# A change to a kernel

A Trainium2 kernel in raw Bass. Each change is traced through the code before it is run; then its result is given, and at the end why.

## The inputs

From the reference program:

~~~python
D_MODEL = 1024
BATCH = 1
SEQ = 512
DEPTH = 1
CHUNK = 64
HEAD_DIM = 64
D_RWKV = 512
D_ATT = 512
D_MIX = D_RWKV + D_ATT
N_RWKV_HEADS = D_RWKV // HEAD_DIM
N_ATT_HEADS = D_ATT // HEAD_DIM
LORA_W = 64
LORA_A = 64
N_LEFT_CHUNKS = 8
BAND = (N_LEFT_CHUNKS + 1) * CHUNK
REL_CLIP = 128
N_REL = CHUNK + REL_CLIP
RMS_EPS = 1e-6
GN_EPS = 64e-5
D_SHIFT = 4 * D_RWKV + LORA_W + LORA_A
D_IN = D_SHIFT + 4 * D_ATT
D_MIX_2 = D_MODEL
SSD_WIDTH = D_MIX_2 // 2
SSD_HEAD_DIM = 64
SSD_HEADS = SSD_WIDTH // SSD_HEAD_DIM
SSD_GROUPS = 2
SSD_STATE = 128
SSD_CONV = 4
SSD_CHUNK = 128
ATTN_WIDTH = D_MIX_2 // 4
ATTN_HEAD_DIM = 64
ATTN_HEADS = ATTN_WIDTH // ATTN_HEAD_DIM
ATTN_BLOCK = 128
CONV_WIDTH = D_MIX_2 - SSD_WIDTH - ATTN_WIDTH
CONV_KERNEL = 31
XBC_WIDTH = SSD_WIDTH + 2 * SSD_GROUPS * SSD_STATE
D_IN_2 = SSD_WIDTH + XBC_WIDTH + SSD_HEADS + 3 * ATTN_WIDTH + ATTN_HEADS + 2 * CONV_WIDTH
N_EXPERT_GROUPS = 4
EXPERTS_PER_GROUP = 8
TOP_K = 2
D_EXPERT = 512
def setup_inputs(seed=0):
    out = dict(first_inputs(seed))
    for name, value in second_inputs(seed + 1).items():
        if name != "x":
            out[name + "_2"] = value
    return out
def setup_inputs(seed=0):
    import zlib
    import numpy as np
    out = dict(_drawn_inputs(seed))
    spreads = {}
    factors = {'b_ada': 3.905,
     'w2': 4.417,
     'k_k': 8.0,
     'k_a': 5.31,
     'lnx_g': 4.336,
     'lnx_b': 8.0,
     'q_norm_g': 8.0,
     'k_norm_g': 8.0,
     'rel_bias': 5.151,
     'norm_mix_g_2': 6.496,
     'ssd_conv_b_2': 7.637,
     'ssd_d_2': 200.0,
     'ssd_norm_g_2': 7.919,
     'fox_f_bias_2': 3.531,
     'fox_norm_g_2': 8.0,
     'cm_conv_b_2': 8.0,
     'cm_ln_g_2': 8.0,
     'cm_ln_b_2': 8.0,
     'norm_ffn_g_2': 5.35,
     'b_router_group_2': 8.0,
     'b_router_expert_2': 8.0,
     'final_norm_g_2': 22.637}
    for name, (base, spread) in spreads.items():
        noise = np.random.default_rng([zlib.crc32(name.encode()), seed]).standard_normal(out[name].shape)
        drawn = base * np.exp(spread * noise) if base else spread * noise
        out[name] = jnp.asarray(drawn.astype(out[name].dtype))
    for name, factor in factors.items():
        out[name] = (out[name] * factor).astype(out[name].dtype)
    return out
~~~

## The kernel

This version passes the check below. Parts that the changes do not touch are left out, as marked.

~~~python
import concourse.bass as bass
from concourse import mybir
from contextlib import ExitStack
P = 128
SEQ, DM = 512, 1024
TT = SEQ // P
KD = DM // P
HD = 64
PAIRS = 4
D_RWKV = 512
N_REL = 192
REL_CLIP, REL_BACK = 128, 63
# ... lines 13 to 19 left out
COLS = [("c", KD), ("c_2", KD), ("norm_g", KD), ("norm_mix_g_2", KD), ("norm_ffn_g_2", KD),
# ... lines 21 to 23 left out
        ("fox_norm_g_2", 2), ("cm_conv_w_2", 2 * CONV_K), ("cm_conv_b_2", 2), ("cm_ln_g_2", 2),
        ("cm_ln_b_2", 2), ("dtf_bias", 1), ("ssd_a_log_2", 1)]
COL_AT, _n = {}, 0
for _name, _w in COLS:
    COL_AT[_name] = _n
    _n += _w
NCOLS = _n
def pack_columns(inputs):
    import numpy as np
    out = np.zeros((P, NCOLS), np.float32)
    for name, w in COLS:
        at = COL_AT[name]
# ... lines 36 to 60 left out
def build_program(nc, A):
    fp32, i32, u32 = mybir.dt.float32, mybir.dt.int32, mybir.dt.uint32
    ALU, ACT, AX = mybir.AluOpType, mybir.ActivationFunctionType, mybir.AxisListType
    MUL, ADD, SUB, MAX, MIN = ALU.mult, ALU.add, ALU.subtract, ALU.max, ALU.min
    V, S, G, T = nc.vector, nc.scalar, nc.gpsimd, nc.tensor
    ctx = ExitStack()
    with ctx:
        def sb(name, shape, dt=fp32):
            return ctx.enter_context(nc.sbuf_tensor(name, shape, dt))
        def sem(name):
            return ctx.enter_context(nc.semaphore(name))
        X = sb("X", [P, TT, DM])
        hT = sb("hT", [P, KD, SEQ])
        yT = sb("yT", [P, KD, SEQ])
        cols = sb("cols", [P, NCOLS])
# ... lines 76 to 84 left out
            def take(self, *shape):
                n = 1
                for d in shape:
                    n *= d
                assert self.at + n <= 36864, (self.at, n)
                a = arena[:, self.at:self.at + n]
                self.at += n
                if len(shape) == 2:
                    a = a.rearrange("p (a b) -> p a b", b=shape[1])
                elif len(shape) == 3:
                    a = a.rearrange("p (a b c) -> p a b c", b=shape[1], c=shape[2])
                return a
        def col(name, k=0):
            return cols[:, COL_AT[name] + k:COL_AT[name] + k + 1]
# ... lines 99 to 115 left out
        def plan(name, by):
            if name in held:
                b = held[name]
                free_banks[0].append(b)
            else:
                b = free_bank()
            bank_of.append(b)
            bank_before.append(last_on[b])
            last_on[b] = len(fills)
            fill_at[name] = len(fills)
            fills.append((name, by))
# ... lines 127 to 239 left out
        for t, half in OUT0:
# ... lines 241 to 284 left out
        plan(("cvar",), "act")
        plan(("st", 2), "dve")
        for i in range(4):
# ... lines 288 to 296 stand in the diff
        plan(("slots",), "dve")
        plan(("places",), "dve")
        given = {"act": {}, "dve": {}}
# ... lines 300 to 307 left out
            def done(self, ins):
                self.n += 1
                ins.then_inc(self.sem, 1)
                self.eng.wait_ge(self.sem, self.n)
        def fill(name, ahead=0):
            n = pe_next[0] + ahead
            assert fills[n][0] == name, (fills[n], name)
            if bank_before[n] is not None:
                old, by = fills[bank_before[n]]
                T.wait_ge(emptied[by], given[by][old])
            return banks[bank_of[n]]
# ... lines 319 to 327 left out
        def take(eng, name):
            eng.wait_ge(filled, fill_at[name] + 1)
            return banks[bank_of[fill_at[name]]]
# ... lines 331 to 389 left out
        s_modst, s_modld = sem("mod_stored"), sem("mod_then_decay_sums_loaded")
# ... lines 391 to 414 left out
        bias = ph2.take(8, 512)
# ... lines 416 to 460 left out
        s_m1free = sem("conv_and_fox_buffers_free")
# ... lines 462 to 473 left out
        xn = yT[:, :, :].rearrange("p k t -> p (k t)").rearrange("p (t d) -> p t d", d=DM)
# ... lines 475 to 477 left out
        CH = lambda c: slice(c * P, (c + 1) * P)
        def sp_block1(sp):
            sp.dma_start(cols[:, :], A["cols"]).then_inc(s_cols, 16)
# ... lines 481 to 511 left out
            sp.wait_ge(s_m1free, 1)
# ... lines 513 to 515 left out
        def pool_block1(eng):
# ... lines 517 to 573 left out
            def mod_cols(i, at):
                eng.dma_start(modc[i], mod_dram[at:at + DM].rearrange("(p k) -> p k", k=KD)).then_inc(s_modld, 16)
# ... lines 576 to 599 left out
            for b in range(step):
                src = bass.AP(er_dram.tensor, 127 - b, [[ERL - step, COPIES], [COPIES * ERL, 8], [1, 512]])
                eng.dma_start(bias[b::step, :, :], src).then_inc(s_biasld, 16)
# ... lines 603 to 605 left out
            done(G.memset(bias[0:64, :, 448:512], -NEG))
            eng.sem_inc(s_const, 1)
        def act_norm(i):
# ... lines 609 to 611 left out
            act.done(S.activation(rstd, ss, ACT.Ln, scale=1.0 / DM, bias=eps_rms))
            act.done(S.activation(rstd, rstd, ACT.Exp, scale=-0.5))
# ... lines 614 to 616 left out
        def act_norm_tile(i, t, junk):
            S.wait_ge(s_blk1, TT * (i - 1) + t + 1)
            act.done(S.activation(junk, X[:, t, :], ACT.Square, accum_out=ss[:, t:t + 1]))
            act.done(S.activation(rstd[:, t:t + 1], ss[:, t:t + 1], ACT.Ln, scale=1.0 / DM, bias=eps_rms))
            act.done(S.activation(rstd[:, t:t + 1], rstd[:, t:t + 1], ACT.Exp, scale=-0.5))
            S.sem_inc(s_sq_rows, 1)
        def act_hT_tile(i, t):
            bank = take(S, ("hT", i, t, 1))
            for j in range(4):
                k = 4 + j
                last = S.activation(hT[:, k, CH(t)], bank[:, CH(j)], ACT.Identity, scale=AB[i][:, k:k + 1],
                                    bias=modc[2 * i][:, k:k + 1])
# ... lines 629 to 644 left out
        def dve_hT_tile(i, t):
            bank = take(V, ("hT", i, t, 0))
            for k in range(4):
                last = V.tensor_scalar(hT[:, k, CH(t)], bank[:, CH(k)], AB[i][:, k:k + 1], modc[2 * i][:, k:k + 1], MUL, ADD)
            empty(V, "dve", last, ("hT", i, t, 0))
        def pe_hT_tile(i, t):
            T.wait_ge(s_xn, NORM0 + TT * (i - 1) + t + 1)
            for half in range(2):
                bank = fill(("hT", i, t, half))
                for j in range(4):
                    last = T.transpose(bank[:, CH(j)], xn_tiles[i - 1][t][:, 4 * half + j::KD], ident[:, :])
                full(last)
        def pe_out_part(i, t, half, bank, ks, first, last):
            for m, k in enumerate(ks):
                ins = T.matmul(bank[:, :], yT[:, k, CH(t)], w_outs[i][:, k, 512 * half:512 * half + 512],
                               start=first and not m, stop=last and m == len(ks) - 1)
            if last:
                full(ins)
# ... lines 663 to 727 left out
        def gram_low(p):
            two = []
# ... lines 730 to 739 left out
        def gram_up(p, j, i, src):
            two = [fill(("gram", p, h, j), h) for h in range(2)]
# ... lines 742 to 756 left out
        def pe_block1(eng):
# ... lines 758 to 934 left out
            def scores(p, t):
# ... lines 936 to 938 left out
                two = [fill(("score", p, t, h), h) for h in range(2)]
# ... lines 940 to 1025 left out
        def act_block1(eng):
# ... lines 1027 to 1042 left out
            for k in range(1, KD, 2):
                bank = take(S, ("hT", 0, k))
                empty(S, "act", S.activation(hT[:, k, :], bank[:, :], ACT.Identity, scale=AB[0][:, k:k + 1],
                                             bias=modc[0][:, k:k + 1]), ("hT", 0, k))
# ... lines 1047 to 1068 left out
            def decay_exp(p):
                eng.wait_ge(s_dec, p + 1)
                S.activation(t_exc, t_exc, ACT.Exp)
                S.activation(fcol[p % 2][:, 0:3], fcol[p % 2][:, 0:3], ACT.Exp)
                S.activation(t_inv, t_cum, ACT.Exp, scale=-1.0)
                act.done(S.activation(t_cum, t_cum, ACT.Exp))
                eng.sem_inc(s_exps, 1)
# ... lines 1076 to 1092 left out
            for p in range(PAIRS):
# ... lines 1094 to 1101 left out
                for i in range(2):
                    for h in range(2):
                        two = b3(take(S, ("gram", p, h, 1 + i))[:, :], 256)
# ... lines 1105 to 1173 left out
            def probs_exp(i, t):
                n = (t + 1) * P
                for h in range(2):
                    u = 2 * (i % 2) + h
                    eng.wait_ge(s_smax, 2 * i + h + 1)
                    act.done(S.activation(sc[:, u, 0:n], sc[:, u, 0:n], ACT.Exp, scale=-1.0, bias=nmx[:, u:u + 1],
# ... lines 1180 to 1191 left out
            act_sigmoid(("agate", 0), (aegs[:, 0, :], None))
            for i, (p, t) in enumerate(STEPS_A):
# ... lines 1194 to 1205 left out
                if t == 3 and p + 1 < PAIRS:
                    act_sigmoid(("agate", p + 1), (aegs[:, (p + 1) % 2, :], None))
# ... lines 1208 to 1214 left out
        def act_sigmoid(name, *tiles):
            sig_at[name] = len(sig_at) + 1
            S.wait_ge(s_sig_in, sig_at[name])
            for e, _ in tiles:
                last = S.activation(e, e, ACT.Ln)
            act.done(last)
            for e, bias in tiles:
                last = S.activation(e, e, ACT.Exp, scale=-1.0, bias=bias) if bias is not None else S.activation(e, e, ACT.Exp, scale=-1.0)
            act.done(last)
            S.sem_inc(s_sig, 1)
        def dve_clamp(name, *tiles):
            sig_clamped[0] += 1
            assert sig_at[name] == sig_clamped[0], name
            for e in tiles:
                last = V.tensor_scalar(e, e, 1.0e18, 1.0, MIN, ADD)
            dve.done(last)
            V.sem_inc(s_sig_in, 1)
        def dve_sigmoid(name):
            V.wait_ge(s_sig, sig_at[name])
# ... lines 1234 to 1247 left out
        def dve_block1(eng):
            eng.wait_ge(s_cols, 16)
            V.tensor_scalar(negw0, cols[:, COL_AT["w0"]:COL_AT["w0"] + 4], -1.0, None, MUL)
            V.tensor_scalar(nega0, cols[:, COL_AT["a0"]:COL_AT["a0"] + 4], -1.0, None, MUL)
            V.tensor_scalar(omka, cols[:, COL_AT["k_a"]:COL_AT["k_a"] + 4], -1.0, 1.0, MUL, ADD)
            V.tensor_scalar(kk1024, cols[:, COL_AT["k_k"]:COL_AT["k_k"] + 4], 1024.0, None, MUL)
            V.tensor_scalar(qneg8, col("q_norm_g"), -HD ** -0.5, None, MUL)
            eng.wait_ge(s_cact_exp, 1)
            silu_into(cact, cact, cols[:, 0:2 * KD])
# ... lines 1257 to 1266 left out
            def shift(name, item, out, mu):
                wait_emptied(eng, name)
                dve.done(V.tensor_tensor(out, raw[:, item % 2, 0:512], raw[:, item % 2, 1:513], SUB))
# ... lines 1270 to 1272 left out
            def proj_shift(p, n):
                j = PROJ_ORDER[n]
                shift(("proj", p, j), 1 + 4 * p + n, gsh[:, p % 2, :] if j == 3 else sh[:, j, :], col("mu_shift", 4 * j + p))
# ... lines 1276 to 1282 left out
            def decays(p):
                dve_sigmoid(("decay", p))
                dve.done(V.tensor_tensor_scan(t_cum, scan_mask, t_ld, 0.0, MUL, SUB))
                cum3 = b3(t_cum)
                dve.done(V.tensor_copy(midf, cum3[:, :, 63]))
                dve.done(V.tensor_tensor(cum3, cum3, midf.rearrange("p (c o) -> p c o", o=1).to_broadcast([P, TT, P]), SUB))
# ... lines 1289 to 1291 left out
            def bonus_in(p):
                dve.done(V.tensor_scalar(t_k2, t_a, col("k_a", p), omka[:, p:p + 1], MUL, ADD))
                dve.done(V.tensor_tensor(t_k2, t_k2, k_, MUL))
                dve.done(V.scalar_tensor_tensor(t_bonus[p % 2], r_, col("r_k", p), t_k2, MUL, MUL))
# ... lines 1296 to 1314 left out
            def pair_out(p):
                dve_sigmoid(("gate", p))
                dve.done(V.tensor_tensor(t_g, t_g, gsh[:, p % 2, :], MUL))
                eng.wait_ge(s_rn, SQUARE["out", p])
                dve.done(V.scalar_tensor_tensor(t_y, t_y, col("lnx_g", p), t_yn, MUL, MUL))
                dve.done(V.scalar_tensor_tensor(t_y, t_y, col("lnx_b", p), t_bonus[p % 2], ADD, ADD))
                dve.done(V.tensor_tensor(yT[:, p, :], t_y, t_g, MUL))
                eng.sem_inc(s_pair, 1)
            shift(("wa",), 0, TW, col("mu_shift", 16))
# ... lines 1324 to 1353 left out
            for p in range(PAIRS):
# ... lines 1355 to 1365 left out
                for i in range(2):
                    for h in range(2):
                        two = b3(take(V, ("gram", p, h, 1 + i))[:, :], 256)
                        m = 4 * h + 2 * i
                        last = V.tensor_copy(LTc[r, m:m + 2, :], two[r, :, r])
# ... lines 1371 to 1423 left out
            def qk_normed(p):
                eng.wait_ge(s_arn, 2 * p + 2)
                V.scalar_tensor_tensor(qns[:, p % 2, :], aq[:, 0, :], qneg8, asq[:, 0, :], MUL, MUL)
                dve.done(V.scalar_tensor_tensor(kns[:, p % 2, :], aq[:, 1, :], col("k_norm_g"), asq[:, 1, :], MUL, MUL))
# ... lines 1428 to 1431 left out
            def gate_made(p):
                dve_sigmoid(("agate", p))
                dve.done(V.tensor_tensor(aegs[:, p % 2, :], aegs[:, p % 2, :], aq[:, 2, :], MUL))
                eng.sem_inc(s_aegate, 1)
            def scores(i, p, t):
                n = (t + 1) * P
                for h in range(2):
# ... lines 1439 to 1441 left out
                    empty(V, "dve", V.tensor_tensor_reduce(
                        out=sc[:, u, 0:n], in0=bank[:, 0:n], in1=bias[:, 2 * p + h, 512 - n:512], scale=1.0,
                        scalar=3.0e38, op0=ADD, op1=MIN, accum_out=nmx[:, u:u + 1]), name)
                    eng.sem_inc(s_smax, 1)
            def probs(i, t):
                n = (t + 1) * P
                both = slice(2 * (i % 2), 2 * (i % 2) + 2)
                eng.wait_ge(s_pexp, 2 * i + 2)
                dve.done(V.reciprocal(rrec[:, both], rsum[:, both]))
# ... lines 1451 to 1454 left out
            def out_rows(p, t):
                name = ("O", p, t)
                bank = take(V, name)
                empty(V, "dve", V.tensor_tensor(yT[:, 4 + p, CH(t)], bank[:, 0:P], aegs[:, p % 2, CH(t)], MUL), name)
# ... lines 1459 to 1461 left out
            for i, (p, t) in enumerate(STEPS_A):
# ... lines 1463 to 1472 left out
                elif not t:
                    eng.wait_ge(s_modld, 16 * 4)
# ... lines 1475 to 1523 left out
        un = m1.take(2, 542)
        cv = m1.take(2, SEQ)
# ... lines 1526 to 1529 left out
        fsc = m1.take(4, SEQ)
        fo = m1.take(2, SEQ)
        acs_high = m1.take(4, SEQ)
        acs_low = yT[:, 0:4, :]
        assert m1.at <= 12352
        m2 = Arena(12352)
        xc = m2.take(8, SEQ)
        xraw = m2.take(2, 516)
        zz = m2.take(4, SEQ)
        e0 = m2.take(4, SEQ)
        cbT = m2.take(2, SEQ)
        xdt = m2.take(TT, 512)
        xde = m2.take(2, 512)
        bmt = m2.take(TT, 2, P)
        prev = m2.take(3, 512)
        dmat = m2.take(2, SEQ)
        l12 = m2.take(SEQ)
        tk = m2.take(TT, 2, 12)
# ... lines 1548 to 1560 stand in the diff
        sgn12, mcol12 = tiny(), tiny()
        fnmx, fsum, frec = tiny(4), tiny(4), tiny(4)
        s_blk1 = sem("block1_done")
        s_sp_in, s_sp_act, s_ac = sem("softplus_ready_for_act"), sem("softplus_act_made"), sem("sums_made")
# ... lines 1565 to 1569 left out
            "fox_squared", "fox_norm_made", "conv_ready_for_act", "conv_act_made"))
        C_CENTERED, C_NORMED = 1, 2
        C_SQUARED, C_NORM, C_EXP = 1, 2, 3
        s_conv = sem("conv_made")
# ... lines 1574 to 1580 stand in the diff
            done = pool.done
            done(G.iota(iota, pattern=[[1, 64]], base=0, channel_multiplier=0, allow_small_or_imprecise_dtypes=True))
            G.memset(half_row[0:MT, :], -4.0)
            done(G.memset(half_row[MT:P, :], -3.0))
# ... lines 1585 to 1599 left out
            done(G.memset(un[:, :, 0:30], 0.0))
            done(G.memset(xraw[:, :, 0:3], 0.0))
# ... lines 1602 to 1608 left out
            spread(acs_low, 0).then_inc(s_modld, 16)
            spread(acs_high, 4).then_inc(s_modld, 16)
            eng.dma_start(wr, A["w_router"].rearrange("(p k) n -> p k n", k=KD)).then_inc(s_gate2, 16)
            eng.dma_start(wrb, bass.AP(A["b_router"].tensor, 0, [[0, P], [1, 36]])).then_inc(s_gate2, 16)
            eng.wait_ge(s_m1free, 1)
            eng.dma_start(gate2, bass.AP(mod_dram.tensor, 5 * DM, [[0, P], [1, DM]])).then_inc(s_gate2, 16)
            for t in range(TT):
                eng.wait_ge(s_xn, NORM0 + TT + t + 1)
                eng.dma_start(xn_dram[CH(t), :], xn_tiles[1][t]).then_inc(s_xnst, 16)
# ... lines 1618 to 1620 left out
        def act_router(eng):
            eng.wait_ge(s_rt_in, 1)
            act.done(S.activation(r_eg, r_eg, ACT.Exp))
            eng.sem_inc(s_rt_exp, 1)
            eng.wait_ge(s_rt_in, 2)
            act.done(S.activation(r_d, r_d, ACT.Exp))
            eng.sem_inc(s_rt_exp, 1)
        def act_block2(eng):
# ... lines 1629 to 1641 left out
            act.done(S.activation(mcol12[0:12], col("ssd_a_log_2")[0:12], ACT.Exp))
            eng.sem_inc(s_sp_act, 1)
            eng.wait_ge(s_const, C_BLOCK2)
            for i in range(2):
                copy_out(("glu_a", i), un[:, i, 30:542])
                if not i:
                    eng.wait_ge(s_sp_in, 1)
                    act.done(S.activation(sp_e, sp_e, ACT.Exp, scale=-1.0))
# ... lines 1650 to 1653 left out
                copy_out(("glu_b", i), cv[:, i, :], func=ACT.Exp, scale=-1.0)
                if not i:
                    act_sigmoid(("glu", 0), (cv[:, 0, :], None))
            for i in range(2):
                copy_out(("fq", i), fq[:, i, :], scale=-HD ** -0.5)
                if not i:
                    act_sigmoid(("glu", 1), (cv[:, 1, :], None))
            for i in range(2):
                copy_out(("fk", i), fk[:, i, :])
            copy_out(("dtf_tok",), tk.rearrange("p c a h -> p (c a h)"), lambda bank: bank[:, 0:96])
            def z_out(i):
                bank = take(S, ("z", i))
                S.activation(zz[:, i, :], bank[:, :], ACT.Copy)
                empty(S, "act", S.activation(e0[:, i, :], bank[:, :], ACT.Exp, scale=-1.0), ("z", i))
                eng.sem_inc(s_zexp, 1)
            def xbc_in(i):
                if i > 1:
                    eng.wait_ge(s_xr, i - 1)
                copy_out(("xbc", i), xraw[:, i % 2, 3:515])
            def xbc_exp(i):
# ... lines 1674 to 1676 left out
                act.done(S.activation(e0[:, i % 2, :], xc[:, i, :], ACT.Exp, scale=-1.0))
                eng.sem_inc(s_xexp, 1)
            def xbc_sigmoid(i):
                act_sigmoid(("xbc", i), (e0[:, i % 2, :], None))
            def probs_exp(i):
                n = (STEPS_F[i][1] + 1) * P
                for h in range(2):
                    u = 2 * (i % 2) + h
                    eng.wait_ge(s_fmx, 2 * i + h + 1)
                    act.done(S.activation(fsc[:, u, 0:n], fsc[:, u, 0:n], ACT.Exp, scale=-1.0, bias=fnmx[:, u:u + 1],
                                          accum_out=fsum[:, u:u + 1]))
                    eng.sem_inc(s_fexp, 1)
# ... lines 1689 to 1694 stand in the diff
            eng.sem_inc(s_dte, 1)
            probs_exp(0)
            for i in range(len(STEPS_F)):
# ... lines 1698 to 1701 left out
                for h in range(2):
                    copy_out(("fPT", i, h), fpt[:, 2 * (i % 2) + h, 0:n], lambda bank: bank[:, 0:n])
                if i:
                    out_rows(i - 1)
# ... lines 1706 to 1711 stand in the diff
            for i in range(2):
                last = S.activation(fpt[:, i, :], fo[:, i, :], ACT.Square)
            act.done(last)
# ... lines 1715 to 1717 left out
            z_out(0)
            for j in range(2):
                copy_out(("btok", j), bmt[:, 2 * j:2 * j + 2, :, :].rearrange("p c g n -> p (c g n)"))
# ... lines 1721 to 1732 stand in the diff
            def ssd_norm(g):
# ... lines 1734 to 1774 stand in the diff
            ssd_norm(1)
        def pe_block2(eng):
            for i in range(2):
                pe_proj(("glu_a", i))
                if not i:
                    wait_emptied(eng, ("fvd", TT - 1))
                    bank = fill(("dtf",))
                    for t in range(TT):
                        last = T.matmul(bank[0:12, CH(t)], dt_rows[:, t, :], ident[:, :], start=True, stop=True)
# ... lines 1784 to 1790 left out
            for c in range(TT):
                for a, src in ((0, L12), (1, AC12)):
                    last = T.transpose(bank[:, (2 * c + a) * 12:(2 * c + a + 1) * 12], src[:, CH(c)], ident[0:12, 0:12])
            full(last)
            wait_emptied(eng, ("dtf_tok",))
            full(T.matmul(fill(("alast",))[:, 0:48], last_row, tk[:, :, 1, :], start=True, stop=True))
            def scores(i):
                g, t = STEPS_F[i]
                n = (t + 1) * P
                two = [fill(("fs", i, h), h) for h in range(2)]
                for h in range(2):
                    r = slice(64 * h, 64 * h + 64)
                    T.matmul(two[h][:, 0:n], fq[r, g, CH(t)], fk[r, g, 0:n], start=True, stop=False)
                for h in range(2):
                    full(T.matmul(two[h][:, CH(t)], ident16, causal16, start=False, stop=True))
            def turn_probs(i):
                t = STEPS_F[i][1]
                for h in range(2):
                    eng.wait_ge(s_fprob, 2 * i + h + 1)
                    bank = fill(("fPT", i, h))
                    for j in range(t + 1):
                        last = T.transpose(bank[:, CH(j)], fsc[:, 2 * (i % 2) + h, CH(j)], ident[:, :])
                    full(last)
            def out_rows(i):
# ... lines 1815 to 1818 left out
                for j in range(t + 1):
                    for h in range(2):
                        last = T.matmul(bank[64 * h:64 * h + 64, 0:P], fv[:, j, (2 * g + h) * HD:(2 * g + h + 1) * HD],
                                        fpt[:, 2 * (i % 2) + h, CH(j)], start=j == 0, stop=j == t)
# ... lines 1823 to 1833 left out
            for n in range(TT):
                bank = fill(("xtok", n))
                for i in range(4):
                    last = T.transpose(bank[:, CH(i)], xc[:, i, CH(n)], ident[:, :])
# ... lines 1838 to 1840 left out
            for n in range(2):
                bank = fill(("cb", n))
                for c in range(TT):
                    last = T.matmul(bank[:, CH(c)], xc[:, 4 + n, CH(c)], xc[:, 6 + n, CH(c)], start=True, stop=True)
                full(last)
            for n in range(2):
                bank = fill(("btok", n))
                for u in range(2):
                    for g in range(2):
                        last = T.transpose(bank[:, CH(2 * u + g)], xc[:, 4 + g, CH(2 * n + u)], ident[:, :])
                full(last)
            def both(name, src):
                bank = fill(name)
                T.matmul(bank[:, :], ones, src[0], start=True, stop=False)
                full(T.matmul(bank[:, :], ones, src[1], start=False, stop=True))
            eng.wait_ge(s_fsq, 1)
            both(("fnorm",), (fpt[:, 0, :], fpt[:, 1, :]))
            eng.wait_ge(s_conv, 1)
            both(("cmean",), (cv[:, 0, :], cv[:, 1, :]))
# ... lines 1860 to 1866 left out
            def ssd_rows(i):
                eng.wait_ge(s_prev, 1)
                eng.wait_ge(s_gm, 2 * i + 2)
                bank = fill(("ys", i))
                for c in range(TT):
                    for u in range(2):
                        hh = 2 * i + u
                        d, cm = ssd_tiles(hh)
                        o = bank[64 * u:64 * u + 64, CH(c)]
                        last = T.matmul(o, xdt[:, c, hh * HD:(hh + 1) * HD], d[:, CH(c)], start=True, stop=c == 0)
                        if c:
                            last = T.matmul(o, prev[:, c - 1, hh * HD:(hh + 1) * HD], cm[:, CH(c)], start=False, stop=True)
# ... lines 1879 to 1884 left out
            both(("cvar",), (fsc[:, 0, :], fsc[:, 1, :]))
            chunk_state(2)
            for i in range(4):
# ... lines 1888 to 1896 stand in the diff
                for half in range(2):
                    wait_emptied(eng, ("hT", 2, t, half))
                if not t:
                    eng.wait_ge(emptied[by], given[by][old])
                for k in range(KD):
                    last = T.matmul(lg_bank[:, 36 * t:36 * t + 36], hT[:, k, CH(t)], wr[:, k, :], start=k == 0, stop=k == KD - 1)
# ... lines 1903 to 1912 stand in the diff
                for half in range(2):
                    pe_out_part(1, 0, half, two[half], (0, 1), False, False)
                eng.wait_ge(s_y2, 2)
                for half in range(2):
                    pe_out_part(1, 0, half, two[half], (2, 3), False, True)
# ... lines 1918 to 1935 left out
                for n in range(2 * TT):
                    last = T.matmul(bank[MT * q:MT * q + MT, 0:NE + NOV], hot_pos[:, n, :], hot_tile[:, n, :], start=n == 0, stop=n == 2 * TT - 1)
            full(last)
# ... lines 1939 to 1944 stand in the diff
            eng.sem_inc(s_sp_in, 1)
            eng.wait_ge(s_sp_act, SP_ALOG)
            V.tensor_scalar(mcol12[0:12], mcol12[0:12], -1.0, None, MUL)
# ... lines 1948 to 1950 left out
            dve.done(V.scalar_tensor_tensor(sp_e, sp_u, -1.0, sp_e, ADD, SUB))
# ... lines 1952 to 1954 left out
            dve.done(V.tensor_tensor(sp_l, sp_l, sp_e, SUB))
# ... lines 1956 to 1959 left out
            def glu_clamp(i):
                wait_emptied(eng, ("glu_b", i))
                dve_clamp(("glu", i), cv[:, i, :])
            def conv_begin(i):
                dve_sigmoid(("glu", i))
                dve.done(V.tensor_tensor(un[:, i, 30:542], cv[:, i, :], un[:, i, 30:542], MUL))
                dve.done(V.tensor_scalar(cv[:, i, :], un[:, i, 30:542], col("cm_conv_w_2", i * CONV_K + 30),
                                         col("cm_conv_b_2", i), MUL, ADD))
            def conv_taps(i, taps):
                for j in taps:
                    dve.done(V.scalar_tensor_tensor(cv[:, i, :], un[:, i, j:j + SEQ], col("cm_conv_w_2", i * CONV_K + j),
                                                    cv[:, i, :], MUL, ADD))
# ... lines 1972 to 1978 left out
            def x_conv(i):
                wait_emptied(eng, ("xbc", i))
                w = lambda j: col("ssd_conv_w_2", i * SSD_K + j)
                dve.done(V.tensor_scalar(xc[:, i, :], xraw[:, i % 2, 3:515], w(3), col("ssd_conv_b_2", i), MUL, ADD))
                for j in range(3):
                    dve.done(V.scalar_tensor_tensor(xc[:, i, :], xraw[:, i % 2, j:j + SEQ], w(j), xc[:, i, :], MUL, ADD))
                eng.sem_inc(s_xr, 1)
                eng.sem_inc(s_xconv, 1)
            fl = lambda a: a.rearrange("p c h -> p (c h)")
            bank = take(V, ("alast",))
            V.tensor_copy(fl(al), bank[:, 0:48])
            empty(V, "dve", V.tensor_tensor(dte, b3(bank[:, 0:48], 12), tk[:, :, 1, :], SUB), ("alast",))
            eng.sem_inc(s_al, 1)
            per_head = lambda a: a.rearrange("p (h o) -> p h o", o=1).to_broadcast([P, 8, HD])
            def cb_out(n):
                bank = take(V, ("cb", n))
                empty(V, "dve", V.tensor_tensor(b3(cbT[:, n, :]), b3(bank[:, :]), tri[:, 1:2, :].to_broadcast([P, TT, P]), MUL), ("cb", n))
            def x_out(n):
                bank = take(V, ("xtok", n))
                empty(V, "dve", V.tensor_tensor(b3(xdt[:, n, :], HD), b3(bank[:, :], HD), per_head(tk[:, n, 0, 0:8]), MUL), ("xtok", n))
            def xdt_decayed(c):
                if c >= 2:
# ... lines 2001 to 2012 stand in the diff
                eng.wait_ge(s_dexp, h + 1)
                V.tensor_tensor(d, d, cbT[:, g, :], MUL)
                dve.done(V.tensor_tensor(cm, cm, xc[:, 6 + g, :], MUL))
                eng.sem_inc(s_gm, 1)
            def z_clamp(i):
                eng.wait_ge(s_zexp, i + 1)
                dve_clamp(("z", i), e0[:, i, :])
            def ssd_gated(i):
                dve_sigmoid(("z", i))
                dve.done(V.tensor_tensor(zz[:, i, :], e0[:, i, :], zz[:, i, :], MUL))
                bank = take(V, ("ys", i))
                empty(V, "dve", V.scalar_tensor_tensor(xc[:, i, :], xc[:, i, :], col("ssd_d_2", i), bank[:, :], MUL, ADD), ("ys", i))
                dve.done(V.tensor_tensor(zz[:, i, :], zz[:, i, :], xc[:, i, :], MUL))
                eng.sem_inc(s_ysq_in, 1)
            def scores(i):
                g, t = STEPS_F[i]
                n = (t + 1) * P
                for h in range(2):
# ... lines 2031 to 2033 left out
                    empty(V, "dve", V.tensor_tensor_reduce(
                        out=fsc[:, u, 0:n], in0=bank[:, 0:n], in1=cumk[:, 2 * g + h, 0:n], scale=1.0,
                        scalar=3.0e38, op0=ADD, op1=MIN, accum_out=fnmx[:, u:u + 1]), name)
                    eng.sem_inc(s_fmx, 1)
            def probs(i):
                n = (STEPS_F[i][1] + 1) * P
                two = slice(2 * (i % 2), 2 * (i % 2) + 2)
                eng.wait_ge(s_fexp, 2 * i + 2)
                dve.done(V.reciprocal(frec[:, two], fsum[:, two]))
                for h in range(2):
                    u = 2 * (i % 2) + h
                    dve.done(V.tensor_scalar(fsc[:, u, 0:n], fsc[:, u, 0:n], frec[:, u:u + 1], None, MUL))
# ... lines 2046 to 2074 left out
            for i in range(2):
                dve.done(V.scalar_tensor_tensor(yT[:, 4 + i, :], fo[:, i, :], col("fox_norm_g_2", i), fpt[:, 0, :], MUL, MUL))
            bank = take(V, ("cmean",))
            V.scalar_tensor_tensor(cv[:, 0, :], bank[:, :], -1.0 / 256, cv[:, 0, :], MUL, ADD)
            empty(V, "dve", V.scalar_tensor_tensor(cv[:, 1, :], bank[:, :], -1.0 / 256, cv[:, 1, :], MUL, ADD), ("cmean",))
            eng.sem_inc(s_cdve, 1)
# ... lines 2081 to 2118 stand in the diff
                    dve.done(V.scalar_tensor_tensor(yT[:, i, :], zz[:, i, :], col("ssd_norm_g_2", i), e0[:, g, :], MUL, MUL))
                eng.sem_inc(s_y2, 1)
            eng.sem_inc(s_slots, 2)
            eng.wait_ge(s_gate2, 48)
# ... lines 2123 to 2126 left out
        def x_clamp(eng, i):
            eng.wait_ge(s_xexp, i + 1)
            dve_clamp(("xbc", i), e0[:, i % 2, :])
        def x_silu(eng, i):
            dve_sigmoid(("xbc", i))
            dve.done(V.tensor_tensor(xc[:, i, :], e0[:, i % 2, :], xc[:, i, :], MUL))
# ... lines 2133 to 2189 left out
        def dve_router(eng):
            done = dve.done
            def first_max(oh, vals, m, n, mi):
# ... lines 2193 to 2196 left out
                done(V.tensor_reduce(mi, c, AX.X, MIN))
# ... lines 2198 to 2202 left out
            done(V.tensor_tensor(r_eg, lg_g, bc(r_m, 4), SUB))
# ... lines 2204 to 2212 left out
            done(V.tensor_tensor(r_d, r_m, r_m1, SUB))
# ... lines 2214 to 2240 left out
            done(V.tensor_tensor(r_xs, r_incl, r_nov, SUB))
# ... lines 2242 to 2247 left out
            done(V.scalar_tensor_tensor(r_xk, r_xk, float(NE - 1), r_ek, ADD, SUB))
# ... lines 2249 to 2282 left out
        yflat = yT[:, :, :].rearrange("p k t -> p (k t)")
# ... lines 2284 to 2338 left out
        def sp_experts(eng):
# ... lines 2340 to 2387 left out
            for t in range(TT):
                eng.wait_ge(s_rows, t + 1)
                eng.dma_start(A["out"][CH(t), :], yg[:, 2 * t, :]).then_inc(s_out, 16)
# ... lines 2391 to 2456 left out
        def pe_experts(eng):
# ... lines 2458 to 2480 left out
            def turn_hidden(tile, steps, n):
                eng.wait_ge(steps.hid, n + 1)
                for j in range(2):
                    last = T.transpose(banks[4][:, CH(j)], tile.hid[:, CH(j)], ident[:, :])
# ... lines 2485 to 2540 left out
            def sums():
# ... lines 2542 to 2569 left out
        def act_experts(eng):
            def gate_exp(tile, steps, ub, n):
                eng.wait_ge(steps.gate_up, n + 2)
                S.activation(tile.hid, banks[1 + ub][:, 0:256], ACT.Exp, scale=-1.0).then_inc(steps.exp, 1)
# ... lines 2574 to 2576 left out
                S.activation(tile.hid, tile.hid, ACT.Exp, scale=-1.0).then_inc(steps.exp, 1)
# ... lines 2578 to 2601 left out
        def dve_experts(eng):
# ... lines 2603 to 2610 left out
            def clamped(tile, steps, n):
                eng.wait_ge(steps.exp, n * 3 + 1)
                V.tensor_scalar(tile.hid, tile.hid, 1.0e18, 1.0, MIN, ADD).then_inc(steps.own, 1)
# ... lines 2614 to 2739 left out
~~~

## The check

Each version is built for the chip and then run in the instruction-level simulator with its race detector on. The run must end, and the outputs must be finite and agree with the reference within bounds. A version can fail by a data race, a semaphore race, a deadlock, NaN or inf, wrong values, a read of memory that it has not written, or a refusal by the build. The simulator fills memory that was never written with NaN and refuses most reads of bytes that still belong to an earlier tile.

## Change 1, to the kernel above

~~~diff
--- before.py
+++ after.py
@@ -288,9 +288,8 @@
             if i < 2:
                 plan(("z", i + 2), "act")
             plan(("ys", i), "dve")
-            if i == 2:
-                plan(("snorm", 0), "act")
-        plan(("snorm", 1), "act")
+        for g in range(2):
+            plan(("snorm", g), "act")
         plan_out(1)
         plan(("logits",), "dve")
         plan(("rank",), "dve")
@@ -1548,13 +1547,14 @@
         al = m2.take(TT, 12)
         dte = m2.take(TT, 12)
         fpt = m2.take(4, SEQ)
+        neg_ln_b = m2.take(2)
         gate2, out_tmp = arena[:, 8192:8192 + DM], arena[:, 9216:9216 + 512]
         assert m2.at <= RING_AT, m2.at
         bsq = bmt.rearrange("p c g n -> p (c g n)").rearrange("p (i t) -> p i t", i=2)
         def ssd_tiles(h):
             u = h % 2
             sums = acs_low[:, h, :] if h < 4 else acs_high[:, h - 4, :]
-            return (dmat[:, u, :] if h // 2 % 2 == 0 else xraw[:, u, 0:SEQ]), sums
+            return (dmat[:, u, :] if h < 2 else xraw[:, u, 0:SEQ] if h < 4 else fpt[:, h - 4, :]), sums
         sp_x, sp_e, sp_u, sp_l = (e0[0:12, 0, :], e0[0:12, 1, :], dmat[0:12, 0, :], dmat[0:12, 1, :])
         L12 = l12[0:12, :]
         AC12 = cactB[0:12, :, :].rearrange("p k m -> p (k m)")
@@ -1574,7 +1574,7 @@
         s_zexp = sem("z_exp_made")
         s_al, s_dte, s_xde = sem("chunk_sums_made"), sem("end_decays_made"), sem("xdt_decayed")
         s_prev = sem("states_made")
-        s_dd, s_dexp, s_gm = sem("decay_logs_made"), sem("decay_matrix_made"), sem("ssd_operands_made")
+        s_dexp, s_gm = sem("decay_matrix_made"), sem("ssd_operands_made")
         s_ysq_in, s_ysq, s_srn = sem("ssd_gated"), sem("ssd_squared"), sem("ssd_norm_made")
         s_gate2 = sem("gate2_loaded")
         def pool_block2(eng):
@@ -1689,6 +1689,14 @@
             def out_rows(i):
                 g, t = STEPS_F[i]
                 copy_out(("fO", i), fo[:, g, CH(t)], lambda bank: bank[:, 0:P])
+            def decay_exp(h):
+                d, sums = ssd_tiles(h)
+                for c in range(TT):
+                    last = S.activation(d[:, CH(c)], sums[:, CH(c)], ACT.Relu, scale=-1.0, bias=tk[:, c, 1, h:h + 1])
+                act.done(last)
+                S.activation(d, d, ACT.Exp, scale=-1.0)
+                act.done(S.activation(sums, sums, ACT.Exp))
+                eng.sem_inc(s_dexp, 1)
             eng.wait_ge(s_al, 1)
             S.activation(dte.rearrange("p c h -> p (c h)"), dte.rearrange("p c h -> p (c h)"), ACT.Exp)
             act.done(S.activation(al.rearrange("p c h -> p (c h)"), al.rearrange("p c h -> p (c h)"), ACT.Exp))
@@ -1706,6 +1714,10 @@
                     xbc_exp(i - 1)
                 if i > 1:
                     xbc_sigmoid(i - 2)
+                if i == 5:
+                    eng.wait_ge(s_modld, 16 * 6)
+                if i in (5, 6):
+                    decay_exp(i - 5)
             out_rows(len(STEPS_F) - 1)
             xbc_exp(7)
             xbc_sigmoid(6)
@@ -1721,12 +1733,6 @@
             copy_out(("fnorm",), fpt[:, 0, :], func=ACT.Ln, scale=1.0 / 256, bias=eps_rms)
             act.done(S.activation(fpt[:, 0, :], fpt[:, 0, :], ACT.Exp, scale=-0.5))
             eng.sem_inc(s_frn, 1)
-            def decay_exp(h):
-                eng.wait_ge(s_dd, h + 1)
-                d, c = ssd_tiles(h)
-                S.activation(d, d, ACT.Exp)
-                act.done(S.activation(c, c, ACT.Exp))
-                eng.sem_inc(s_dexp, 1)
             def y_square(i, out):
                 act.done(S.activation(out, zz[:, i, :], ACT.Square))
                 eng.sem_inc(s_ysq, 1)
@@ -1734,41 +1740,39 @@
                 copy_out(("snorm", g), e0[:, g, :], func=ACT.Ln, scale=1.0 / 256, bias=eps_rms)
                 act.done(S.activation(e0[:, g, :], e0[:, g, :], ACT.Exp, scale=-0.5))
                 eng.sem_inc(s_srn, 1)
+            decay_exp(2)
+            decay_exp(3)
             eng.wait_ge(s_cdve, C_CENTERED)
             for i in range(2):
                 last = S.activation(fsc[:, i, :], cv[:, i, :], ACT.Square)
             act.done(last)
             eng.sem_inc(s_cact2, 1)
-            decay_exp(0)
-            decay_exp(1)
+            decay_exp(4)
             eng.wait_ge(s_xc, 8)
             z_out(1)
             copy_out(("cvar",), fsc[:, 0, :], func=ACT.Ln, scale=1.0 / 256, bias=eps_rms)
             act.done(S.activation(fsc[:, 0, :], fsc[:, 0, :], ACT.Exp, scale=-0.5))
             eng.sem_inc(s_cact2, 1)
+            decay_exp(5)
             eng.wait_ge(s_cdve, C_NORMED)
             for i in range(2):
-                last = S.activation(un[:, i, 0:SEQ], cv[:, i, :], ACT.Exp, scale=-1.0)
+                last = S.activation(un[:, i, 0:SEQ], cv[:, i, :], ACT.Exp, scale=-1.0, bias=neg_ln_b[:, i:i + 1])
             act.done(last)
             eng.sem_inc(s_cact2, 1)
-            decay_exp(2)
-            decay_exp(3)
             act_sigmoid(("cnv",), (un[:, 0, 0:SEQ], None), (un[:, 1, 0:SEQ], None))
             act_sigmoid(("z", 0), (e0[:, 0, :], None))
             z_out(2)
-            for i in range(4):
-                if 0 < i < 3:
-                    decay_exp(2 * i + 2)
-                    decay_exp(2 * i + 3)
-                if i == 1:
-                    z_out(3)
-                if i < 2:
-                    eng.wait_ge(s_ysq_in, i + 1)
-                    y_square(i, bsq[:, i, :])
-                if i < 3:
-                    act_sigmoid(("z", i + 1), (e0[:, i + 1, :], None))
-                if i == 2:
-                    ssd_norm(0)
+            decay_exp(6)
+            decay_exp(7)
+            eng.wait_ge(s_ysq_in, 1)
+            y_square(0, bsq[:, 0, :])
+            act_sigmoid(("z", 1), (e0[:, 1, :], None))
+            z_out(3)
+            act_sigmoid(("z", 2), (e0[:, 2, :], None))
+            act_sigmoid(("z", 3), (e0[:, 3, :], None))
+            eng.wait_ge(s_ysq_in, 2)
+            y_square(1, bsq[:, 1, :])
+            ssd_norm(0)
             eng.wait_ge(s_ysq_in, 4)
             for i in (2, 3):
                 y_square(i, xdt[:, i, :])
@@ -1888,9 +1892,6 @@
                 if i < 2:
                     pe_proj(("z", i + 2))
                 ssd_rows(i)
-                if i == 2:
-                    eng.wait_ge(s_ysq, 2)
-                    both(("snorm", 0), (bsq[:, 0, :], bsq[:, 1, :]))
             lg_bank = banks[bank_of[fill_at[("logits",)]]]
             old, by = fills[bank_before[fill_at[("logits",)]]]
             def logits(t):
@@ -1903,10 +1904,12 @@
                 if t == TT - 1:
                     full(last)
             def first_tile():
-                two = [fill(("out", 1, 0, half), 1 + half) for half in range(2)]
+                two = [fill(("out", 1, 0, half), 2 + half) for half in range(2)]
                 eng.wait_ge(s_m1free, 1)
-                for half in range(2):
-                    pe_out_part(1, 0, half, two[half], (4, 5, 6, 7), True, False)
+                pe_out_part(1, 0, 0, two[0], (4, 5, 6, 7), True, False)
+                eng.wait_ge(s_ysq, 2)
+                both(("snorm", 0), (bsq[:, 0, :], bsq[:, 1, :]))
+                pe_out_part(1, 0, 1, two[1], (4, 5, 6, 7), True, False)
                 eng.wait_ge(s_ysq, 4)
                 both(("snorm", 1), (xdt[:, 2, :], xdt[:, 3, :]))
                 eng.wait_ge(s_y2, 1)
@@ -1939,6 +1942,7 @@
         s_y2, s_chosen, s_hot = sem("y2_made"), sem("experts_chosen"), sem("slots_hot")
         def dve_block2(eng):
             eng.wait_ge(s_const, C_BLOCK2)
+            dve.done(V.tensor_scalar(neg_ln_b, cols[:, COL_AT["cm_ln_b_2"]:COL_AT["cm_ln_b_2"] + 2], -1.0, None, MUL))
             bank = take(V, ("dtf",))
             empty(V, "dve", V.tensor_scalar(sp_x, bank[0:12, :], col("dtf_bias")[0:12], sgn12[0:12], ADD, MUL), ("dtf",))
             dve.done(V.scalar_tensor_tensor(sp_e, sp_x, -1.0, sp_x, MUL, MAX))
@@ -2001,12 +2005,6 @@
                     eng.wait_ge(filled, fill_at[("st", c - 2)] + 1)
                 dve.done(V.tensor_tensor(b3(xde[:, c % 2, :], HD), b3(xdt[:, c, :], HD), per_head(dte[:, c, 0:8]), MUL))
                 eng.sem_inc(s_xde, 1)
-            def decay_logs(h):
-                d, sums = ssd_tiles(h)
-                for c in range(TT):
-                    last = V.tensor_scalar(d[:, CH(c)], sums[:, CH(c)], tk[:, c, 1, h:h + 1], 0.0, SUB, MIN)
-                dve.done(last)
-                eng.sem_inc(s_dd, 1)
             def ssd_operands(h):
                 d, cm = ssd_tiles(h)
                 g = h // 4
@@ -2081,38 +2079,33 @@
             state(0)
             xdt_decayed(2)
             state(1)
-            eng.wait_ge(s_modld, 16 * 6)
-            decay_logs(0)
-            decay_logs(1)
+            ssd_operands(0)
+            ssd_operands(1)
             eng.wait_ge(s_cact2, C_NORM)
             for i in range(2):
-                dve.done(V.scalar_tensor_tensor(cv[:, i, :], cv[:, i, :], col("cm_ln_g_2", i), fsc[:, 0, :], MUL, MUL))
-                dve.done(V.tensor_scalar(cv[:, i, :], cv[:, i, :], col("cm_ln_b_2", i), None, ADD))
+                last = V.scalar_tensor_tensor(cv[:, i, :], cv[:, i, :], col("cm_ln_g_2", i), fsc[:, 0, :], MUL, MUL)
+            dve.done(last)
             eng.sem_inc(s_cdve, 1)
             state(2)
             eng.sem_inc(s_prev, 1)
-            ssd_operands(0)
-            ssd_operands(1)
-            decay_logs(2)
-            decay_logs(3)
             eng.wait_ge(s_cact2, C_EXP)
             dve_clamp(("cnv",), un[:, 0, 0:SEQ], un[:, 1, 0:SEQ])
-            dve_sigmoid(("cnv",))
-            for i in range(2):
-                dve.done(V.tensor_tensor(yT[:, 6 + i, :], un[:, i, 0:SEQ], cv[:, i, :], MUL))
-            eng.sem_inc(s_m1free, 1)
             z_clamp(0)
             ssd_operands(2)
             ssd_operands(3)
-            for i in range(4):
-                if 0 < i < 3:
-                    decay_logs(2 * i + 2)
-                    decay_logs(2 * i + 3)
-                    ssd_operands(2 * i + 2)
-                    ssd_operands(2 * i + 3)
+            dve_sigmoid(("cnv",))
+            for i in range(2):
+                last = V.scalar_tensor_tensor(yT[:, 6 + i, :], cv[:, i, :], col("cm_ln_b_2", i), un[:, i, 0:SEQ], ADD, MUL)
+            dve.done(last)
+            eng.sem_inc(s_m1free, 1)
+            ssd_gated(0)
+            for i in (1, 2):
+                z_clamp(i)
+                ssd_operands(2 * i + 2)
+                ssd_operands(2 * i + 3)
+            z_clamp(3)
+            for i in range(1, 4):
                 ssd_gated(i)
-                if i < 3:
-                    z_clamp(i + 1)
             for g in range(2):
                 eng.wait_ge(s_srn, g + 1)
                 for i in (2 * g, 2 * g + 1):
~~~

### Trace

1. Inventory, in diff order.
 - Plan: ("snorm",0) moves from after ("ys",2) to after ("ys",3).
 - `neg_ln_b`, two columns, is added at the end of arena m2.
 - `ssd_tiles`: heads 0,1 use dmat, heads 2,3 use xraw, heads 4..7 use fpt[:,0..3].
 - `s_dd` and `decay_logs` go. ACT's `decay_exp` now makes the logs with Relu, and heads 0,1 run inside the fox loop at i = 5, 6 after `wait_ge(s_modld, 16 * 6)`.
 - The ACT tail is reordered, and the conv Exp gains a bias.
 - PE: snorm 0 moves into `first_tile`, and the `out` fills are taken 2 and 3 ahead.
 - DVE: `neg_ln_b` is written first, the cm_ln_b add is folded into the final multiply, and the tail is reordered.

2. Formula. The old log was min(sums - tk, 0). The new one is d = Relu(-sums + tk), then Exp(-d), and -relu(tk - sums) equals min(sums - tk, 0). The bias `tk[:, c, 1, h:h + 1]` is a [P,1] operand, which ACTIVATE takes. The four Relus read `sums`; `act.done(last)` follows before the in-place Exp of `sums`. ScalarE is strict FIFO by the Trainium skill's PSUM page, and Relu stands in every table set by its ScalarE page. The values agree.

3. Conv fold. Old: cv = cv*g*r + b, Exp(-cv), product sig*cv. New: Exp(-cv + neg_ln_b), with neg_ln_b = -b, and then (cv + b)*sig. These are the same. The two norm operations touch different cv slices, and `dve.done(last)` covers both before `s_cdve` rises to C_NORMED. ACT reads neg_ln_b only after that wait, long after the `dve.done` on its write. `cols` was awaited in dve_block1.

4. Space. m2 starts at 12352. The takes are 4096+1032+2048+2048+1024+2048+1024+1024+1536+1024+512+96+48+48+2048 = 19656, giving 32008, now 32010 floats. `assert m2.at <= RING_AT` has RING_AT left out, so the margin is unseen. Arena's own limit of 36864 is met. Eight more bytes would fail only if the old fit was exact to within one float.

5. Does the early write to floats 32008..32009 hit a block 1 buffer still in use? It follows `eng.wait_ge(s_const, C_BLOCK2)` and all of DVE's block 1. Block 1's arena layout and the pool lines behind C_BLOCK2 are left out. Whether, say, an xn tile lies there while PE turns its last half cannot be told. This stays a residual doubt without a printed conflict.

6. Is dmat free when ACT writes it at i = 5? DVE used it as sp_u and sp_l. The sums in AC12 come from that softplus, and the spread DMAs copy those sums and then raise s_modld. The four earlier loads make 64 and the spreads make 96. ACT waits 96, so both the sums and the old dmat reads lie behind it. tk was written by ACT's own `copy_out(("dtf_tok",)...)`. The spreads' waits are left out, but the printed order puts the sums before `alast`, which ACT passed before the loop; no printed line makes them need ACT past i = 5.

7. xraw for heads 2,3: ACT now writes where formerly DVE did. Could x_conv(7) still be reading? `x_conv` ends each tap with `dve.done` and raises s_xr and s_xconv. xbc_exp(7) reads xc[:,7], and its wait is in lines 1674-1676, left out. In any case xbc_sigmoid(6) and the later `s_xc` traffic follow it, and decay_exp(2) comes after all of these. A correct xbc_exp(7) has to follow x_conv(7), the last xraw reader. It holds, on that reading.

8. fpt for heads 4..7. fpt[:,0] is last read by DVE in `yT[:, 4 + i, :] ... fpt[:, 0, :]`, each with `dve.done`, before the C_CENTERED increment. decay_exp(4) sits after `wait_ge(s_cdve, C_CENTERED)`. fpt[:,1] is read by PE for fnorm, and ACT has taken that bank. fpt[:,2..3] served fox step 7, whose fO bank ACT copied out in `out_rows(len(STEPS_F) - 1)`. MATMULs complete in program order. All four slices are free.

9. Tile pairing. DVE's ssd_operands and PE's ssd_rows both call `ssd_tiles`, so they follow the new map. s_dexp rises in order h = 0..7 and DVE waits h+1. No head reuses another head's tile, so the old reuse hazard disappears. `s_dd` has no remaining printed user.

10. Sigmoid order. ACT: cnv, z0, z1, z2, z3. DVE clamps: cnv, z_clamp(0), then 1, 2, 3. The assert `sig_at[name] == sig_clamped[0]` holds.

11. Deadlock walk. DVE operands 0,1 need s_dexp 2, made in the fox loop. C_NORM needs cvar, from PE after ACT's squares; decay_exp(4) needs nothing from DVE past CENTERED. C_NORMED then leads to the Exp, C_EXP, clamp cnv and z_clamp(0) (s_zexp 1 from z_out(0)). Operands 2,3 need s_dexp 4, already past. ACT then does sigmoid cnv, sigmoid z0, z_out(2), decays 6,7, and waits s_ysq_in 1. That is raised by ssd_gated(0), which needs ys0: PE has s_prev and s_gm 2, and z2's projection precedes it. z_clamp(1), operands 4,5, z_clamp(2) (s_zexp 3) and operands 6,7 (s_dexp 8) need only what ACT did before its s_ysq_in wait. z_clamp(3) needs z_out(3): ACT gets there after ysq_in 1 and clamp z1, both earlier on DVE. Then gated 1..3 run. No cycle.

12. PE end. Fills in order are ys2, ys3, snorm0, snorm1, out0, out1. At `first_tile` the next fill is snorm0, so `2 + half` names out0 and out1. `fill` may wait for the banks' former users; if rotation is over eight banks those are z2 and ys0, emptied by z_out(2) and ssd_gated(0), neither of which depends on snorm. free_bank is left out. PE then waits m1free (DVE, before gated 0), s_ysq 2 (y_square 1), and s_ysq 4 after gated 3. Fulls run snorm0, snorm1, out0, out1, in fill order. Open out groups sit in banks other than snorm's.

13. Overwrites at the tail. ssd_norm(0) writes e0[:,0], last read by gated(0), behind ysq_in 2. ssd_norm(1) writes e0[:,1] behind ysq_in 4. y_square(0) writes bsq over bmt, last read by chunk_state(2), before ys0 on PE. y_square(2,3) writes xdt behind gated(3), hence behind ys3. yT[:,0..3], the old acs_low, is written after gated(3) too. Ordered.

14. m1free. After it, m1 bytes may be overwritten, while acs_high is still read for heads 4..7. The old code also released before those heads, with the same addresses, but that alone settles nothing. The printed loads behind it are gate2, at 8192..9215, and the SP loads in lines 513-515, left out. acs_high is the last m1 take, 2048 floats, and its start is not printed. The order of release against use has not been made stricter or looser by this diff.

15. Weighing. No fault is met on the printed lines. The riskiest new access is ACT's write of fpt[:,0] in decay_exp(4), closed by `eng.wait_ge(s_cdve, C_CENTERED)`. Remaining doubts are the early neg_ln_b write against unseen block 1 buffers, a possible race, and the unseen RING_AT. The forecast is a pass.

Verdict before the run: it passes the check (chance of passing: 82 in 100).

### Result

The version passed the check. It also gave the right result on a Trainium2 chip.

## Why change 1 passed

A near version produced NaN or inf:

~~~text
NonfiniteError: dt.float32@yT_set:[[4096, 128], [1, 128]]_acted has 7136 nonfinite elements, 43.5546875%
~~~

From that version to this one (the hunks that bear on the fault; 6 others are left out):

~~~diff
--- before.py
+++ after.py
@@ -1691,4 +1690,12 @@
                 g, t = STEPS_F[i]
                 copy_out(("fO", i), fo[:, g, CH(t)], lambda bank: bank[:, 0:P])
+            def decay_exp(h):
+                d, sums = ssd_tiles(h)
+                for c in range(TT):
+                    last = S.activation(d[:, CH(c)], sums[:, CH(c)], ACT.Relu, scale=-1.0, bias=tk[:, c, 1, h:h + 1])
+                act.done(last)
+                S.activation(d, d, ACT.Exp, scale=-1.0)
+                act.done(S.activation(sums, sums, ACT.Exp))
+                eng.sem_inc(s_dexp, 1)
             eng.wait_ge(s_al, 1)
             S.activation(dte.rearrange("p c h -> p (c h)"), dte.rearrange("p c h -> p (c h)"), ACT.Exp)
@@ -1723,11 +1734,4 @@
             act.done(S.activation(fpt[:, 0, :], fpt[:, 0, :], ACT.Exp, scale=-0.5))
             eng.sem_inc(s_frn, 1)
-            def decay_exp(h):
-                d, sums = ssd_tiles(h)
-                for c in range(TT):
-                    last = S.activation(d[:, CH(c)], sums[:, CH(c)], ACT.Exp, bias=ntk[:, c, h:h + 1])
-                act.done(last)
-                act.done(S.activation(sums, sums, ACT.Exp))
-                eng.sem_inc(s_dexp, 1)
             def y_square(i, out):
                 act.done(S.activation(out, zz[:, i, :], ACT.Square))
@@ -2010,5 +2010,5 @@
                 g = h // 4
                 eng.wait_ge(s_dexp, h + 1)
-                V.scalar_tensor_tensor(d, d, 1.0, cbT[:, g, :], MIN, MUL)
+                V.tensor_tensor(d, d, cbT[:, g, :], MUL)
                 dve.done(V.tensor_tensor(cm, cm, xc[:, 6 + g, :], MUL))
                 eng.sem_inc(s_gm, 1)
~~~

The near version broke at the decay matrix's Exp. Its exponent is `sums - tk`, which is positive wherever the column lies before the row, the entries that `tri` later removes. The kernel keeps it bounded: `ACT.Relu, scale=-1.0, bias=tk[:, c, 1, h:h + 1]` gives max(tk - sums, 0), and `S.activation(d, d, ACT.Exp, scale=-1.0)` then yields at most 1. Before the change, `SUB, MIN` with 0.0 did the same.

The near version took `ACT.Exp, bias=ntk[:, c, h:h + 1]` straight from `sums`, and clamped only afterwards with `V.scalar_tensor_tensor(d, d, 1.0, cbT[:, g, :], MIN, MUL)`. The message names `yT` with 4096 elements per row and 128 by 128 entries; `acs_low = yT[:, 0:4, :]`, so this is one `sums[:, CH(c)]` block going through ACT. 7136 of 16384 is 43.55%, below the 8128 entries strictly on one side of the diagonal, which fits fp32 overflow of the unneeded half. The checker stops at the inf, before the later MIN could make it 1.

The deciding rule, that an activation's result on the way must be finite, comes from the message; the check as printed asks for finite outputs and lists NaN or inf among the failures. The near version's effect on a chip is not shown.

The trace in hindsight. Step 2 decided it: it showed the clamp stays inside the exponent, though it never said that the unclamped Exp overflows.

Step 7 is false at "decay_exp(2) comes after all of these": the printed `eng.wait_ge(s_xc, 8)` follows `decay_exp(4)`. The order there rests on the left-out wait in `xbc_exp`.

Step 14 is false at "stricter or looser": `decay_exp(4)` and `decay_exp(5)`, which read `acs_high`, now precede the Exp behind C_EXP and with it the `s_m1free` increment, so the order is stricter for those two heads' reads on ACT.

Steps 4, 5, 6, 12 and 14 also leaned on left-out lines (RING_AT, C_BLOCK2, the spreads' waits, `free_bank`, the SP loads). The result settles the RING_AT fit; the simulator met no race on the early `neg_ln_b` write.

To carry over. When the exponent of a masked decay moves to another engine, check that it is clamped before the Exp, including entries the mask will discard, since a clamp on the result can leave inf on the way.
